# A change to a kernel

A Trainium2 kernel in Tile. Each change is traced through the code before it is run; then its result is given, and at the end why.

## The inputs

From the reference program:

~~~python
D_MODEL = 1024
BATCH = 1
SEQ = 256
DEPTH = 4
GRID_W = 64
CTX_LEN = 256
N_MIXERS = 3
D_FF = 4 * D_MODEL
RMS_EPS = 1e-6
ROPE_BASE = 10000.0
Q_BLOCK = 128
FOURIER_GROUPS = 4
DIFF_HEADS = D_MODEL // 128
DIFF_HEAD_DIM = D_MODEL // (2 * DIFF_HEADS)
DIFF_V_DIM = 2 * DIFF_HEAD_DIM
MLA_HEADS = 16
MLA_NOPE_DIM = 64
MLA_ROPE_DIM = 32
MLA_V_DIM = 64
MLA_Q_RANK = 256
MLA_KV_RANK = 128
MLA_DOWN = MLA_Q_RANK + MLA_KV_RANK + MLA_ROPE_DIM
N_FOURIER = (DEPTH + 2) // 3
N_DIFF = (DEPTH + 1) // 3
N_MLA = DEPTH // 3
DEPTH_2 = 1
N_META = 16
MIX_WIDTH = D_MODEL
POOL_WIDTH = MIX_WIDTH // 2
POOL_WINDOWS = (2, 4, 8, 16)
N_POOL_GROUPS = 4
POOL_GROUP = POOL_WIDTH // N_POOL_GROUPS
GLA_HEADS = 4
GLA_VDIM = MIX_WIDTH - POOL_WIDTH
GLA_HEAD_V = GLA_VDIM // GLA_HEADS
GLA_KDIM = GLA_VDIM // 2
GLA_HEAD_K = GLA_KDIM // GLA_HEADS
GATE_RANK = 16
GATE_NORMALIZER = 16.0
CHUNK = 64
N_GROUPS = 4
EXPERTS_PER_GROUP = 4
N_EXPERTS = N_GROUPS * EXPERTS_PER_GROUP
EPS = 1e-6
def setup_inputs(seed=0):
    out = dict(first_inputs(seed))
    for name, value in second_inputs(seed + 1).items():
        if name != "x":
            out[name + "_2"] = value
    return out
def setup_inputs(seed=0):
    import zlib
    import numpy as np
    out = dict(_drawn_inputs(seed))
    spreads = {}
    factors = {'diff_lambda_q1': 7.6,
     'diff_subln_g': 3.131,
     'mla_q_norm_g': 8.0,
     'mla_kv_norm_g': 8.0,
     'b_router_group_2': 21.829,
     'b_router_expert_2': 4.819}
    for name, (base, spread) in spreads.items():
        noise = np.random.default_rng([zlib.crc32(name.encode()), seed]).standard_normal(out[name].shape)
        drawn = base * np.exp(spread * noise) if base else spread * noise
        out[name] = __import__('jax').numpy.asarray(drawn.astype(out[name].dtype))
    for name, factor in factors.items():
        out[name] = (out[name] * factor).astype(out[name].dtype)
    return out
~~~

## The kernel

This version passes the check below. Parts that the changes do not touch are left out, as marked.

~~~python
import math
from collections import deque
from contextlib import ExitStack
from itertools import chain
import numpy as np
import concourse.bass as bass
import concourse.tile as tile
from concourse import mybir
from concourse.masks import make_identity
F32 = mybir.dt.float32
F32R = mybir.dt.float32r
I32 = mybir.dt.int32
# ... lines 13 to 16 left out
P = 128
D = 1024
NT = D // P
LAT = 256
# ... lines 21 to 27 left out
META = 16
MOD_STEP = 1024
MORE = 3
SEQ2 = META + LAT
# ... lines 32 to 35 left out
def _rows(w, kt):
    n = w.shape[1]
    return w.reshape(kt, P, n).transpose(1, 0, 2).reshape(P, kt * n)
def _cols(v):
    v = v.reshape(v.shape[:-1] + (v.shape[-1] // P, P))
# ... lines 41 to 130 left out
def _tables():
# ... lines 132 to 136 left out
    s0 = sin[:, :P].copy()
# ... lines 138 to 150 left out
    start = np.ones((P, SEQ2), np.float32)
# ... lines 152 to 159 left out
def prepare(i, stages=ALL):
    a = dict(_tables())
    x = np.concatenate([i["x"][0], i["ctx"][0]], axis=0)
    a["x0"] = _rows(x if stages[0] == 0 else x.T, x.shape[0] // P if stages[0] == 0 else NT)
# ... lines 164 to 168 left out
    a["g_last"] = _cols(np.stack([i["final_g"], i["norm_mix_w_2"][0]]))
# ... lines 170 to 195 left out
class Weights:
# ... lines 197 to 218 left out
    def piece(s):
# ... lines 220 to 228 left out
        hi, lo = s.hl[u]
        s.b.split(s.raw[u][:, c], hi[:, c], lo[:, c])
# ... lines 231 to 251 left out
class Builder:
    def __init__(s, ctx, tc, a, out, stages, dump):
        s.ctx, s.tc, s.nc, s.a, s.out, s.dump = ctx, tc, tc.nc, a, out, dump
        nc = s.nc
        s.fix = ctx.enter_context(tc.tile_pool(name="fix", bufs=1))
        s.ps = ctx.enter_context(tc.tile_pool(name="ps", bufs=1, space=PSUM))
# ... lines 258 to 265 left out
        if stages[0] > 0:
            for n, shape in (("mod_b", [P, 4, 48]), ("g_mix", [P, 4, NT]), ("g_mlp", [P, 4, NT]), ("g_last", [P, 2, NT])):
                setattr(s, n, s.const(n, shape))
# ... lines 269 to 278 left out
        s.hhi = s.fix.tile([P, NT, TOK + 2], F32R, name="hhi")
        s.hlo = s.fix.tile([P, NT, TOK + 2], F32R, name="hlo")
        s.scale = None
        s.csilu = s.fix.tile([P, 2 * NT + 30], F32, name="csilu")
        nc.vector.memset(s.csilu, 0.0)
        nc.scalar.activation(s.csilu[:, :2 * NT].rearrange("p (k r) -> p k r", r=2), s.cond, AF.Silu)
# ... lines 285 to 289 left out
    def const(s, name, shape, pool=None, dt=F32):
        t = (pool or s.fix).tile(shape, dt, name=f"c_{name}")
        v = t
        if len(shape) == 3:
            v = t.rearrange("p a b -> p (a b)")
        src = s.a[name]
        if len(src.shape) == 3:
# ... lines 297 to 300 left out
        return s.ps.tile([P, TOK], F32, name=name, tag=tag, bufs=BANKS[tag])
    def split(s, src, hi, lo):
        s.nc.scalar.copy(hi, src)
        return s.nc.vector.tensor_sub(lo, src, hi.bitcast(F32))
    def mm(s, out, terms, start=True, stop=True):
        n = len(terms)
        for i, (lh, ll, rh, rl) in enumerate(terms):
# ... lines 308 to 310 left out
            last = s.nc.tensor.matmul(out, lh, rl, start=False, stop=l)
        return last
    def streams(s, n):
        return [(r, slice(r * LAT, (r + 1) * LAT)) for r in range(n // LAT)]
    def sq_acc(s, src, q=0):
        n = src.shape[-1]
        k, acc, last = s.acc.get(q, (0, None, None))
        tag, bufs = ("acc", 2) if k == 0 else ("sq", 3)
        new = s.fix.tile([P, SEQ2], F32, name="sq", tag=tag, bufs=bufs)[:, :n]
# ... lines 320 to 324 left out
        else:
            last = new
        s.acc[q] = (k + 1, acc, last)
        if s.scale is not None:
            hi, lo, a = s.hhi[:, k, LAT:TOK], s.hlo[:, k, LAT:TOK], s.scale[:, k, 0:1]
            s.nc.scalar.activation(hi, src, AF.Copy, scale=a)
            s.nc.vector.scalar_tensor_tensor(lo, src, a, hi.bitcast(F32), op0=ALU.mult, op1=ALU.subtract)
    def row_rsqrt(s, accs, n, ch, name, tag="b"):
# ... lines 333 to 345 left out
        for t, k in toks:
            nc.tensor.matmul(r[:, t * P:t * P + k], rs[:k, t:t + 1].to_broadcast([k, P]), s.ident[:k, :k],
                             start=True, stop=True)
        return r
    def rsqrt(s, out, src, scale):
        nc, (p, w) = s.nc, src.shape
        v = s.fix.tile([P, 4], F32, name="rsv", tag="rsv", bufs=4)[:p, :w]
        q = s.fix.tile([P, 4], F32, name="rsq", tag="rsq", bufs=4)[:p, :w]
        nc.scalar.activation(q, src, AF.Sqrt, bias=s.eps[:p], scale=scale)
        nc.vector.tensor_scalar(v, src, scale, EPS, op0=ALU.mult, op1=ALU.add)
        nc.vector.reciprocal(q, q)
        nc.vector.tensor_mul(v, v, q)
        nc.vector.scalar_tensor_tensor(v, v, -0.5, q, op0=ALU.mult, op1=ALU.mult)
        nc.vector.scalar_tensor_tensor(out, v, 1.5, q, op0=ALU.add, op1=ALU.mult)
    def rstd(s, n, name, q=0):
        _, acc, last = s.acc.pop(q)
        return s.row_rsqrt([acc, last], n, D, name)
    def norm_h(s, q, a, b, name):
# ... lines 364 to 366 left out
        for ct in range(NT):
            u = s.fix.tile([P, LAT], F32, name="u", tag="u", bufs=3)
            hi, lo = s.hhi[:, ct, c], s.hlo[:, ct, c]
            nc.vector.scalar_tensor_tensor(u, s.x[:, ct, c], a[:, ct, q:q + 1], r[:, :LAT], op0=ALU.mult, op1=ALU.mult)
            nc.scalar.activation(hi, u, AF.Identity, bias=b[:, ct, q:q + 1])
            nc.vector.scalar_tensor_tensor(lo, u, b[:, ct, q:q + 1], hi.bitcast(F32), op0=ALU.add, op1=ALU.subtract)
# ... lines 373 to 376 left out
    def late_norm(s, l):
        b = s.modt[l][:, 24:32, 0:1].to_broadcast([P, NT, 2])
        s.split(b, s.hhi[:, :, TOK:], s.hlo[:, :, TOK:])
        s.scale = s.amod[l][:, 1]
        def after(q):
            s.scale, s.late = None, s.rstd(LAT, f"mlp{l}{q}", q)
        return after
    def mod_steps(s, l, pool, parts=((0, 1), (2, 3), (4, 5)), bufs=4):
# ... lines 385 to 394 left out
        for part in parts:
# ... lines 396 to 407 left out
            nc.scalar.copy(sb[:, :n], ps[:, :n])
# ... lines 409 to 415 left out
    def mod_rows(s, l, c, m, sb):
# ... lines 417 to 421 left out
        ct = slice(8 * c, 8 * c + 8 * m)
        nc.vector.tensor_add(s.modt[l][:, ct].rearrange("p (j q) x -> p j q x", j=4), v[:, :, :, 0:2],
                             s.mod_b[:, l, ct].rearrange("p (j q) -> p j q", j=4).unsqueeze(3).to_broadcast([P, 4, 2 * m, 2]))
        for k, g in ((1, s.g_mix), (4, s.g_mlp)):
            if c <= k < c + m:
                nc.vector.scalar_tensor_tensor(s.amod[l][:, k // 4], s.modt[l][:, 8 * k:8 * k + 8], 1.0,
                                               g[:, l, :].unsqueeze(2).to_broadcast([P, NT, 2]), op0=ALU.add, op1=ALU.mult)
    def mod_sums(s, l, pool, cs=(0, 1, 2), bufs=4):
# ... lines 430 to 440 left out
        for c in cs:
            streams = range(2 if l == 1 or (l == 2 and c == 0) else 1)
            acc = [pool.tile([P, 2048], F32, name=f"macc{l}_{c}{r}", tag=f"macc{r}", bufs=1) for r in streams]
            for kt in range(NT):
                for z in range(2):
                    w = raws.popleft()
                    for r in streams:
                        a, k = acc[r][:, z * UC:(z + 1) * UC], s.csilu[:, 2 * kt + r:2 * kt + r + 1]
                        if kt == 0:
                            with s.tc.issue_after(s.anchors[0]):
                                nc.scalar.activation(a, w, AF.Copy, scale=k)
                        else:
                            for h in range(0, UC, MOD_STEP):
                                v = slice(h, h + MOD_STEP)
                                with s.tc.issue_after(s.anchors[1]):
                                    nc.vector.scalar_tensor_tensor(a[:, v], w[:, v], k, a[:, v], op0=ALU.mult, op1=ALU.add)
                    load()
                    yield
            ps = s.bank(f"mod{l}_{c}", "a")
            for r in streams:
                for j in range(4):
                    nc.tensor.matmul(ps[32 * j:32 * j + 32, :], s.pick[:, 1 - r:33 - r], acc[r][:, j * TOK:(j + 1) * TOK],
                                     start=r == 0, stop=r == len(streams) - 1, skip_group_check=True)
            sb = s.fix.tile([P, TOK], F32, name=f"modsb{l}_{c}", tag="tmp", bufs=4)
            nc.scalar.copy(sb, ps)
            yield
            s.mod_rows(l, 2 * c, 2, sb)
            yield
    def residual(s, ct, ps, gates, streams, stats=True):
        for q, c in streams:
            s.nc.vector.scalar_tensor_tensor(s.x[:, ct, c], ps[:, c], gates[:, ct, q:q + 1], s.x[:, ct, c],
                                             op0=ALU.mult, op1=ALU.add)
            if stats:
                s.sq_acc(s.x[:, ct, c], q)
# ... lines 475 to 483 stand in the diff
        def part(ps, u, c, ks):
            s.mm(ps[:, c], [(u[0][:, k * P:(k + 1) * P], u[1][:, k * P:(k + 1) * P], hi[:, k, c], lo[:, k, c])
                            for k in ks], start=0 in ks, stop=NT - 1 in ks)
        if head:
            us = [s.w.take() for _ in range(head)]
            pss = [s.bank(f"gk{m}", "wwwaa"[m]) for m in range(head)]
            cols = [slice(0, w)] if late or together or n == LAT else [c for _, c in streams]
            for c in cols:
                for k in range(NT):
                    for m in range(head):
                        part(pss[m], us[m], c, [k])
                        if c is cols[-1] and k == NT - 1:
                            s.w.free()
                            evac(m, pss[m], streams)
                            s.w.tick()
        if n == LAT:
            tail = 0
        for m in range(head, mts - tail):
            u, ps = s.w.take(), s.bank(f"gk{m}", "w")
            part(ps, u, slice(0, w), range(NT))
            s.w.free()
            evac(m, ps, streams)
            s.w.tick()
        if tail:
            us = [s.w.take() for _ in range(tail)]
            for q, c in streams:
# ... lines 510 to 522 left out
    def mlp(s, l, n, filler, after):
# ... lines 524 to 526 left out
        with s.tc.tile_pool(name=f"mlp{l}", bufs=1) as ph:
            fill = filler(ph)
            hid = {}
            if n == LAT:
                rms = ph.tile([P, LAT], F32, name="rms")
                nc.vector.tensor_copy(rms, s.late[:, :LAT])
                src, w = [v[:, :, LAT:] for v in (s.hhi, s.hlo)], LAT + 2
            else:
                src = w = None
            def up(c):
                hid[c] = tuple(ph.tile([P, 4, n], F32R, name=f"hid{q}_{c}", tag=f"hid{q}", bufs=2)
                               for q in range(2))
                def evac(m, ps, _):
# ... lines 540 to 549 left out
                    s.anchors = nc.scalar.copy(hid[c][0][:, m], q[:, :n]).ins, nc.vector.tensor_sub(
                        hid[c][1][:, m], q[:, :n], hid[c][0][:, m].bitcast(F32)).ins
# ... lines 552 to 557 left out
            def down(c):
                hl = hid.pop(c)
                for z in range(4):
                    u = s.w.take()
                    for m in range(2):
# ... lines 563 to 566 left out
                        s.residual(2 * z + m, ps, gates, streams, stats=c == 7 and ("last" if l == 3 else True))
# ... lines 568 to 603 left out
    def biased(s, gb, gates):
        def evac(ct, ps, streams):
            for q, c in streams:
                t = s.fix.tile([P, LAT], F32, name="y", tag="u", bufs=3)
                s.nc.scalar.activation(t, ps[:, c], AF.Identity, bias=gb[:, ct, q:q + 1], scale=gates[:, ct, q:q + 1])
# ... lines 609 to 611 left out
    def fourier(s, l, n, fill):
        nc, j = s.nc, l // 3
        modt = s.modt[l]
        with s.tc.tile_pool(name=f"four{l}", bufs=1) as ph:
# ... lines 616 to 618 left out
            for name, w in (("dft_ch", 768), ("dft_seq", 1024)):
                raw = ph.tile([P, 1024], F32, name=f"raw_{name}", tag="rawtab", bufs=1)
                nc.sync.dma_start(raw[:, :w], s.a[name])
                hi = ph.tile([P, w], F32R, name=f"{name}_hi")
                lo = ph.tile([P, w], F32R, name=f"{name}_lo")
                s.split(raw[:, :w], hi, lo)
                tabs[name] = [t.rearrange("p (k c) -> p k c", k=2) for t in (hi, lo)]
# ... lines 626 to 632 left out
            def stage1(g):
                hi = ph.tile([P, nt, 258], F32R, name=f"abh{g}", tag="abh", bufs=2)
                lo = ph.tile([P, nt, 258], F32R, name=f"abl{g}", tag="abl", bufs=2)
                ab[g] = (hi, lo)
                for t in range(nt):
                    ps = s.bank(f"s1_{g}{t}", "a")
                    c = slice(t * P, (t + 1) * P)
                    s.mm(ps[:, :258], [(s.hhi[:, 2 * g + k, c], s.hlo[:, 2 * g + k, c], chh[:, k], chl[:, k])
                                       for k in range(2)])
                    s.split(ps[:, :258], hi[:, t], lo[:, t])
                    next(fill, None)
            def stage2(g):
                hi, lo = ab.pop(g)
                pp, pq = s.bank(f"p{g}", "w"), s.bank(f"q{g}", "w")
                for q, c in s.streams(n):
                    s.mm(pp[:, c], [(hi[:, 2 * q + t, 0:P], lo[:, 2 * q + t, 0:P], sqh[:, t, 0:256], sql[:, t, 0:256])
                                    for t in range(2)])
                for q, c in s.streams(n):
                    main = [(hi[:, 2 * q + t, P:256], lo[:, 2 * q + t, P:256], sqh[:, t, 256:512], sql[:, t, 256:512])
                            for t in range(2)]
                    s.mm(pq[:, c], main[:1], stop=False)
                    s.mm(pq[0:1, c], [(hi[:, 2 * q + t, 256:257], lo[:, 2 * q + t, 256:257], sqh[:, t, 0:256],
# ... lines 655 to 658 left out
                nc.scalar.copy(sp, pp[:, :n])
                nc.scalar.copy(sq, pq[:, :n])
                for k, (src, sc, other) in enumerate(((sq, 1, pp), (sp, 0, pq))):
                    f = s.fix.tile([P, TOK], F32, name="f", tag="tmp", bufs=4)
                    nc.vector.scalar_tensor_tensor(f[:, :n], src, m1[:, sc:sc + 1], other[:, :n],
                                                   op0=ALU.mult, op1=ALU.add)
                    s.split(f[:, :n], fhi[:, 2 * g + k], flo[:, 2 * g + k])
# ... lines 666 to 673 left out
            nc.vector.tensor_mul(gb, modt[:, 16:24, :], fb[:, j, :].unsqueeze(2).to_broadcast([P, NT, 2]))
            s.gemm_k8(n, s.biased(gb, modt[:, 16:24]), src=(fhi, flo), after=s.late_norm(l))
    def fourier_first(s):
        nc = s.nc
        H = P + 1
        with s.tc.tile_pool(name="first", bufs=1) as ph:
# ... lines 680 to 683 left out
            for name, w in (("dft_half", 516), ("dft_ch", 768)):
# ... lines 685 to 687 left out
                s.split(raw, *hl)
# ... lines 689 to 694 left out
            s.g_last = s.const("g_last", [P, 2, NT])
# ... lines 696 to 699 left out
            for t in range(4):
# ... lines 701 to 709 left out
                for u in (t - 1, t):
                    for z in range(2):
                        c = slice(z * TOK, (z + 1) * TOK)
                        q = s.fix.tile([P, TOK], F32, name="xn", tag="tmp", bufs=4)
                        nc.vector.tensor_scalar(q, xt[:, u, c], rs[:, u:u + 1], None, op0=ALU.mult)
                        s.split(q, s.hhi[:, 2 * u + z, :TOK], s.hlo[:, 2 * u + z, :TOK])
# ... lines 716 to 721 left out
            F = ph.tile([P, NT, 2, W], F32, name="F", tag="big")
            for ct in range(NT):
                z, c = ct // 4, slice(ct % 4 * P, (ct % 4 + 1) * P)
                for r in range(2):
                    ps = s.bank(f"sd{ct}{r}", "w")
                    s.mm(ps[:, :W], [(s.hhi[:, 4 * r + 2 * t + z, c], s.hlo[:, 4 * r + 2 * t + z, c], half[0][:, t],
                                      half[1][:, t]) for t in range(2)])
                    nc.scalar.copy(F[:, ct, r], ps[:, :W])
                next(fill)
            next(fill)
            with s.tc.issue_after(s.mod_dma.ins):
# ... lines 733 to 736 left out
            nc.vector.tensor_scalar(b16, modt[:, 0:8], 16.0, None, op0=ALU.mult)
# ... lines 738 to 740 left out
            s.split(c0, Fm[0][:, :, :, 0], Fm[1][:, :, :, 0])
            for ct in range(NT):
                for r in range(2):
                    hi, lo, v = (t[:, ct, r, 1:] for t in (*Fm, F))
                    a = s.amod[0][:, 0, ct, r:r + 1]
                    nc.scalar.activation(hi, v, AF.Copy, scale=a)
                    nc.vector.scalar_tensor_tensor(lo, v, a, hi.bitcast(F32), op0=ALU.mult, op1=ALU.subtract)
                if ct < 4:
                    next(fill)
            for g in range(4):
# ... lines 751 to 757 left out
                last = s.mm(vq[:, :, 0:P], [(ch[0][:, k, P:2 * P], ch[1][:, k, P:2 * P], Fm[0][:, 2 * g + k, :, H + 1:],
# ... lines 759 to 763 left out
                nc.scalar.activation(sp, vp, AF.Copy, scale=m1[:, 0:1])
                nc.scalar.copy(sq, vq)
                nc.scalar.copy(rp[:, :, 0:P - 1], vp[:, :, P - 1:0:-1])
                nc.scalar.activation(rsp[:, :, 0:P - 1], vp[:, :, P - 1:0:-1], AF.Copy, scale=m1[:, 0:1])
                on_act = nc.scalar.copy(rq[:, :, 0:P - 1], vq[:, :, P - 1:0:-1]).ins
# ... lines 769 to 771 left out
                stt(fa[:, :, 0:H], sq, m1[:, 1:2], vp, op0=ALU.mult, op1=ALU.add)
                nc.vector.tensor_add(fb_[:, :, 0:H], sp, vq)
                stt(fa[:, :, H:], rq[:, :, m], m1[:, 0:1], rp[:, :, m], op0=ALU.mult, op1=ALU.add)
                on_dve = stt(fb_[:, :, H:], rq[:, :, m], m1[:, 2:3], rsp[:, :, m], op0=ALU.mult, op1=ALU.add).ins
                for k, v in enumerate((fa, fb_)):
                    s.split(v.rearrange("p r k -> p (r k)"), s.hhi[:, 2 * g + k, :TOK], s.hlo[:, 2 * g + k, :TOK])
                with s.tc.issue_after(on_act), s.tc.issue_after(on_dve):
                    s.w.tick([1, 2, 2, 2][g])
                with s.tc.issue_after(last.ins):
# ... lines 781 to 783 left out
            nc.vector.tensor_mul(gb, modt[:, 16:24, :], fb[:, 0, :].unsqueeze(2).to_broadcast([P, NT, 2]))
# ... lines 785 to 791 left out
    def diff(s, l, n, fill):
# ... lines 793 to 796 left out
        with s.tc.tile_pool(name="diff", bufs=1) as ph:
# ... lines 798 to 807 left out
            nc.vector.tensor_scalar(subg, subg, 1 - LAM_INIT, None, op0=ALU.mult)
# ... lines 809 to 811 left out
            scale = 64 ** -0.5
            units = []
            def project_first():
                us = [s.w.take() for _ in range(3)]
                pss = [s.bank(f"pj0{q}", "w") for q in range(3)]
                for q, c in s.streams(TOK):
                    for k in range(NT):
                        for (wh, wl), ps in zip(us, pss):
                            s.mm(ps[:, c], [(wh[:, k * P:(k + 1) * P], wl[:, k * P:(k + 1) * P], s.hhi[:, k, c],
                                             s.hlo[:, k, c])], start=k == 0, stop=k == NT - 1)
                s.w.free(3)
                return pss
            def project(h, which, ps=None):
                if ps is None:
                    wh, wl = s.w.take()
                    ps = s.bank(f"pj{h}{which}", "w")
                    s.mm(ps, [(wh[:, k * P:(k + 1) * P], wl[:, k * P:(k + 1) * P], s.hhi[:, k, :TOK], s.hlo[:, k, :TOK])
# ... lines 829 to 831 left out
                if which == 0:
                    nc.scalar.activation(r, ps, AF.Copy, scale=scale)
                else:
                    nc.scalar.copy(r, ps)
# ... lines 836 to 839 left out
                hi, lo = qk[h, which] = tuple(ph.tile([P, TOK], F32R, name=f"qk{h}{which}{q}", tag=f"qk{which}{q}",
# ... lines 841 to 846 left out
                s.split(r, hi, lo)
                s.w.tick()
            def v_turn(h, r):
# ... lines 850 to 852 left out
                s.split(tp.rearrange("p (k e) -> p k e", k=4), *vt[h])
            def softmax(h, qt):
# ... lines 855 to 873 left out
                nc.vector.tensor_scalar(st[:, 2, 1], st[:, 2, 1], nlam, None, op0=ALU.mult)
                p = pp[h, qt] = ph.tile([P, nq, nk], F32, name=f"p{h}{qt}", tag=f"p{qt}", bufs=2)
                for z in range(nq):
                    nc.scalar.activation(e[1][:, z], e[1][:, z], AF.Copy, scale=st[:, 2, 1, z:z + 1])
                    nc.vector.scalar_tensor_tensor(p[:, z], e[0][:, z], st[:, 2, 0, z:z + 1], e[1][:, z],
                                                   op0=ALU.mult, op1=ALU.add)
            pt = {}
            def turn(h, qt):
# ... lines 882 to 885 left out
                hi, lo = pt[h, key]
                p = pp.pop((h, qt))
                tp = s.bank(f"tp{h}{qt}", "b")
                if qt < 2:
# ... lines 890 to 892 left out
                    s.split(tp.rearrange("p (k e) -> p k e", k=4), hi[:, :, c], lo[:, :, c])
                else:
# ... lines 895 to 898 left out
                    s.split(tp.rearrange("p (k e) -> p k e", k=2), hi, lo)
            def pv(h):
# ... lines 901 to 905 left out
                nc.scalar.copy(o[:, h], ps)
            rn = {}
            def rnorm(g, heads):
# ... lines 909 to 915 left out
                nc.scalar.activation(r[rows], ss[rows], AF.Sqrt, bias=s.eps[rows], scale=1.0 / P)
                nc.vector.reciprocal(r[rows], r[rows])
                rn[g] = tuple(ph.tile([P, TOK], F32R, name=f"rn{g}{q}", tag=f"rnp{q}", bufs=1) for q in range(2))
                s.split(r[rows], rn[g][0][rows], rn[g][1][rows])
            def normed(h, r=None):
                g, j = divmod(h, 4)
                if r is None:
                    r = s.bank(f"rb{h}", "b")
                    q = slice(32 * j, 32 * j + 32)
                    nc.tensor.matmul(r, s.thirty_r[q, :], rn[g][0][q], start=True, stop=False)
                    nc.tensor.matmul(r, s.thirty_r[q, :], rn[g][1][q], start=False, stop=True)
                t = s.fix.tile([P, TOK], F32, name="on", tag="tmp", bufs=4)
                nc.vector.scalar_tensor_tensor(t, o[:, h], subg, r, op0=ALU.mult, op1=ALU.mult)
                s.split(t, s.hhi[:, h, :TOK], s.hlo[:, h, :TOK])
# ... lines 930 to 935 left out
            for i in range(8 + 1):
# ... lines 937 to 944 left out
                if i == 7:
                    for h in range(0, 4):
                        normed(h)
# ... lines 948 to 951 left out
            for h in range(4, 7):
                normed(h)
            q = s.fix.tile([P, TOK], F32, name="osq", tag="tmp", bufs=4)
            nc.scalar.activation(q, o[:, 7], AF.Square)
            normed(7, s.row_rsqrt([q], TOK, P, "o7"))
            s.gemm_k8(n, lambda ct, ps, streams: s.residual(ct, ps, modt[:, 16:24], streams), head=5, tail=3,
                      after=s.norm_mlp(l), late=True)
    def mla(s, l, n, fill):
# ... lines 960 to 963 left out
        with s.tc.tile_pool(name="mla", bufs=1) as ph:
# ... lines 965 to 967 left out
            scale = 96 ** -0.5
# ... lines 969 to 972 left out
            def queries():
# ... lines 974 to 979 left out
                for q in range(2):
                    t = s.fix.tile([P, TOK], F32, name="cqn", tag="tmp", bufs=4)
                    nc.vector.scalar_tensor_tensor(t[:, :LAT], cq[:, q], gq[:, q:q + 1], rq[:, :LAT],
                                                   op0=ALU.mult, op1=ALU.mult)
                    s.split(t[:, :LAT], cqh[:, q], cql[:, q])
            for r, tk in s.streams(TOK):
                for k in range(NT):
                    for q, ((wh, wl), ps) in enumerate(zip(us, pss)):
                        if q >= 2 * r:
                            m = P if q < 3 else 64
                            c = slice(k * m, (k + 1) * m)
                            s.mm(ps[:m, tk], [(wh[:, c], wl[:, c], s.hhi[:, k, tk], s.hlo[:, k, tk])],
# ... lines 992 to 1002 left out
            nc.vector.scalar_tensor_tensor(t, ckv, gkv, rkv, op0=ALU.mult, op1=ALU.mult)
            kvh, kvl = (ph.tile([P, TOK], F32R, name=f"kv{q}") for q in range(2))
            on_act = nc.scalar.copy(kvh, t).ins
            on_dve = nc.vector.tensor_sub(kvl, t, kvh.bitcast(F32)).ins
# ... lines 1007 to 1010 left out
            with s.tc.issue_after(on_act):
                nc.scalar.copy(kr[0:64], pss[3][0:64])
# ... lines 1013 to 1016 left out
            s.split(kr[0:64], *(k[0:64] for k in keys[0][1]))
            def same(b, j):
                for q, copy in enumerate((nc.vector.tensor_copy, nc.scalar.copy)):
                    copy(keys[b][j][q][ropes[j]], keys[0][1][q][0:64].bitcast(F32))
            same(0, 0)
            ws, vs, qs, pp, pt = {}, {}, {}, {}, {}
            def values(g):
                wh, wl = ws["kv"] = s.w.take()
                vs[g] = v = s.x[:, g % 2 * 4:g % 2 * 4 + 4, LAT:]
                for k in range(0, 4, 2):
# ... lines 1027 to 1030 left out
                    nc.scalar.copy(v[:, k:k + 2], ps.rearrange("p (z c) -> p z c", z=2))
# ... lines 1032 to 1042 left out
            def key(h):
# ... lines 1044 to 1047 left out
                for z in range(2):
                    hi, lo = keys[h // 2 % 2][z]
                    s.split(ps[parts[z]], hi[parts[z]], lo[parts[z]])
            def query(h):
# ... lines 1052 to 1058 left out
                nc.scalar.activation(q32, ps, AF.Copy, scale=scale)
# ... lines 1060 to 1063 left out
                s.split(q32, *qp)
# ... lines 1065 to 1076 left out
            def turn(h, qt):
# ... lines 1078 to 1083 left out
                (nc.scalar.copy if qt == 1 else nc.vector.tensor_copy)(
                    pt[h][:, :, qt * P:(qt + 1) * P], tp.rearrange("p (k e) -> p k e", k=4))
            sums = ph.tile([P, 2, 16], F32, name="sums")
            def pv(h):
# ... lines 1088 to 1095 left out
                nc.scalar.copy(o32, ps[:, :LAT])
# ... lines 1097 to 1099 left out
                rx = ph.tile([P, 4, 64], F32, name="rx", tag="rx", bufs=2)
                nc.vector.tensor_copy(rx, rs.rearrange("p a b -> p (a b)").unsqueeze(2).to_broadcast([P, 4, 64]))
                for qt in range(2):
                    nc.tensor.matmul(r[:, qt * P:(qt + 1) * P], rx[:, 2 * qt:2 * qt + 2].rearrange("p a b -> p (a b)"),
                                     s.ident, start=True, stop=True)
                nc.vector.tensor_mul(o32, o32, r[:, :LAT])
                s.split(o32, s.hhi[:, h // 2, :LAT], s.hlo[:, h // 2, :LAT])
# ... lines 1107 to 1133 left out
    def meta_tokens(s):
# ... lines 1135 to 1137 left out
        acc = meta[:, 3 * P:3 * P + META]
        meta = meta[:, :P]
        nc.sync.dma_start(meta, s.a["meta"])
        meta = meta.rearrange("p (c t) -> p c t", c=NT)
        nc.scalar.activation(sq, meta, AF.Square)
        nc.vector.reduce_sum(acc, sq.rearrange("p c t -> p t c"), axis=AX.X)
        r = s.row_rsqrt([acc], META, D, "meta")
        nc.vector.tensor_mul(meta, meta, s.g_last[:, 1].unsqueeze(2).to_broadcast([P, NT, META]))
        nc.vector.tensor_mul(meta, meta, r[:, :META].unsqueeze(1).to_broadcast([P, NT, META]))
        s.split(meta, s.hhi[:, :, :META], s.hlo[:, :, :META])
    def mix_second(s, ph, h, g, r_ffn):
        nc = s.nc
        s.yhi = ph.tile([P, NT, LAT], F32R, name="yhi")
        s.ylo = ph.tile([P, NT, LAT], F32R, name="ylo")
        st = s.bank("st_mix2", "b")
        sums = [s.acc.pop(q) for q in range(2)]
        for t in range(2):
            for q, (_, acc, last) in enumerate(sums):
                for i, a in enumerate((acc, last)):
                    c = 4 * t + 2 * q
                    nc.tensor.matmul(st[:, c:c + 2], a[:, t * P:(t + 1) * P], s.ones[:, 0:2], start=i == 0, stop=i == 1)
        stv = st[:, 0:8].rearrange("p (t q r) -> p q t r", t=2, q=2)[:, :, :, 0]
        rs = s.fix.tile([P, 4], F32, name="rs_mix2", tag="rs", bufs=4)
        v = s.fix.tile([P, 4], F32, name="v_mix2", tag="rs", bufs=4)
        s.rsqrt(rs[:, 0:2], stv[:, 0], 1.0 / D)
        nc.vector.tensor_mul(v[:, 0:2], rs[:, 0:2], rs[:, 0:2])
        nc.vector.tensor_mul(v[:, 0:2], v[:, 0:2], stv[:, 1])
        s.rsqrt(rs[:, 2:4], v[:, 0:2], 1.0 / D)
        nc.vector.tensor_mul(rs[:, 2:4], rs[:, 2:4], rs[:, 0:2])
        r = s.bank("r_mix2", "b")
# ... lines 1168 to 1178 stand in the diff
                for q in range(4):
                    nc.tensor.transpose(tp[:, q * P:(q + 1) * P], s.x[:, 4 * z + q, LAT + t * P:LAT + (t + 1) * P], s.ident)
                nc.scalar.activation(h[t][:, z * 512:(z + 1) * 512], tp, AF.Copy, scale=rs[:, t:t + 1])
        with s.tc.tile_pool(name="mixers", bufs=1) as mx:
            s.mixers(mx)
        return s.out_second(h, g, r_ffn)
    def out_second(s, h, g, rs):
        nc = s.nc
        n = [[v[:, 4 * t:4 * t + 4, LAT:TOK] for v in (s.hhi, s.hlo)] for t in range(2)]
        ss = s.fix.tile([P, 4], F32, name="ss", tag="rs", bufs=4)
        nT = {}
        def finish(t, z, ps):
            c = slice(z * 512, (z + 1) * 512)
            nc.vector.tensor_add(h[t][:, c], h[t][:, c], ps)
            tp = s.bank(f"nT{t}{z}", "b")
            for k in range(4):
                nc.tensor.transpose(tp[:, k * P:(k + 1) * P], h[t][:, z * 512 + k * P:z * 512 + (k + 1) * P], s.ident)
            nT[t, z] = q = s.fix.tile([P, TOK], F32, name="nT", tag="tmp", bufs=4)
            j = s.fix.tile([P, TOK], F32, name="sqr", tag="tmp", bufs=4)
            acc = ss[:, 2 * z + t:2 * z + t + 1]
            if t and z:
                nc.vector.scalar_tensor_tensor(j, h[t][:, c], 1.0, h[t][:, c], op0=ALU.mult, op1=ALU.mult, accum_out=acc)
            for k in range(4):
                nc.scalar.activation(q[:, k * P:(k + 1) * P], tp[:, k * P:(k + 1) * P], AF.Copy, scale=s.gT[:, 4 * z + k:4 * z + k + 1])
            if not (t and z):
                nc.scalar.activation(j, h[t][:, c], AF.Square, accum_out=acc)
        def spread(t, z):
            s.split(nT[t, z].rearrange("p (k t) -> p k t", k=4), s.hhi[:, 4 * z:4 * z + 4, t * P:(t + 1) * P],
                    s.hlo[:, 4 * z:4 * z + 4, t * P:(t + 1) * P])
# ... lines 1208 to 1212 left out
        def by_token(t, z):
            q = s.fix.tile([P, TOK], F32, name="n", tag="tmp", bufs=4)
            nc.vector.tensor_mul(q, h[t][:, z * 512:(z + 1) * 512], g[:, z * 512:(z + 1) * 512])
            s.split(q.rearrange("p (a b) -> p a b", a=2), *(v[:, 2 * z:2 * z + 2] for v in n[t]))
# ... lines 1217 to 1244 left out
    def ffn_second(s, mo, h, rs, lg, n, later):
        nc = s.nc
        perm, comb, large = s.route(mo, lg, rs, later)
        s.experts(mo, perm, comb, large, rs, n, h)
        g = s.const("g_out", [P, D], mo)
        ss = mo.tile([P, 4], F32, name="ss_out")
        halves = [(z, t, h[t][:, z * 512:(z + 1) * 512]) for z in range(2) for t in range(2)]
        for z, t, v in halves:
            j = s.fix.tile([P, TOK], F32, name="sqr", tag="tmp", bufs=4)
            acc = ss[:, 2 * z + t:2 * z + t + 1]
            if z + t < 2:
                nc.scalar.activation(j, v, AF.Square, accum_out=acc)
            else:
                nc.vector.scalar_tensor_tensor(j, v, 1.0, v, op0=ALU.mult, op1=ALU.mult, accum_out=acc)
        nc.vector.tensor_add(ss[:, 0:2], ss[:, 0:2], ss[:, 2:4])
        r = mo.tile([P, 2], F32, name="r_out")
        s.rsqrt(r, ss[:, 0:2], 1.0 / D)
        for z, t, v in halves:
            c = slice(z * 512, (z + 1) * 512)
            nc.vector.scalar_tensor_tensor(v, v, r[:, t:t + 1], g[:, c], op0=ALU.mult, op1=ALU.mult)
            nc.sync.dma_start(s.out[t * P:(t + 1) * P, c], v)
    def mixers(s, mx):
        nc = s.nc
        new = lambda shape, name, dt=F32, **k: mx.tile(shape, dt, name=name, **k)
        gup = s.const("gate_up", [16, 256], mx)
        gb = s.const("gate_b", [P, 2], mx)
        glag = s.const("gla_g", [P, 1], mx)
        pools = s.const("pool_s", [P, 4], mx)
# ... lines 1273 to 1285 stand in the diff
        e3 = new([P, 3, 2, SEQ2], "e3", tag="e3")
        eb, enb, ke = (e3[:, k] for k in range(3))
        def gates():
            z, t = enb, eb
            for i in range(2):
                ps = s.bank(f"gate{i}", "b")
                nc.tensor.matmul(ps[:, :SEQ2], gup[:, i * P:(i + 1) * P], glr, start=True, stop=True)
                nc.scalar.activation(z[:, i], ps[:, :SEQ2], AF.Identity, bias=gb[:, i:i + 1])
            nc.scalar.activation(t, z, AF.Abs)
            nc.scalar.activation(t, t, AF.Exp, scale=-1.0)
            nc.scalar.activation(t, t, AF.Ln, bias=1.0)
            nc.vector.scalar_tensor_tensor(z, z, 0.0, t, op0=ALU.min, op1=ALU.subtract)
            for i in range(2):
                nc.vector.tensor_tensor_scan(b[:, i], cstart, z[:, i], 0.0, ALU.mult, ALU.add)
            nc.vector.tensor_scalar(bl[:, :, 0:1], b[:, :, 15:16], 1.0 / 16, None, op0=ALU.mult)
            ends = b[:, :, x].rearrange("p a (c t) -> p a c t", c=4)[:, :, :, 63]
            nc.vector.tensor_scalar(bl[:, :, 1:5], ends, 1.0 / 16, None, op0=ALU.mult)
            nc.scalar.activation(eb, b, AF.Exp, scale=1.0 / 16)
            nc.scalar.activation(enb, b, AF.Exp, scale=-1.0 / 16)
            nc.scalar.activation(dec, bl, AF.Exp)
            for i in range(2):
                c0 = 0
                for c, c1 in enumerate(CHUNK_ENDS[:4]):
# ... lines 1309 to 1314 stand in the diff
            s.mm(ps[:, :SEQ2], [(wh[:, k * P:(k + 1) * P], wl[:, k * P:(k + 1) * P], s.hhi[:, k, :SEQ2],
                                 s.hlo[:, k, :SEQ2]) for k in range(NT)])
            s.w.free()
            return ps
        v = new([P, 2, 512], "v")
        vm = new([16, 512], "vm")
        def turn(src, j, dst, dstm):
            c = slice(j * P, (j + 1) * P)
            tp = s.bank(f"t2_{j}", "b")
            nc.tensor.transpose(tp[:16, 0:P], src[:, 0:16], s.ident)
            for t in range(2):
                nc.tensor.transpose(tp[:, (t + 1) * P:(t + 2) * P], src[:, META + t * P:META + (t + 1) * P], s.ident)
            nc.scalar.copy(dstm[:, c], tp[:16, 0:P])
            nc.scalar.copy(dst[:, :, c], tp[:, P:3 * P].rearrange("p (t e) -> p t e", t=2))
        vs = []
        for j in range(4):
            ps = tile8(j)
# ... lines 1332 to 1338 stand in the diff
                turn(vs[j - 1], j - 1, v, vm)
        kt = new([P, 2, LAT], "kt")
        kend = new([P, 2, SEQ2], "kend")
        qz = new([P, 4, LAT], "qz")
        nc.gpsimd.memset(qz, 0.0)
        nc.gpsimd.memset(kend[:, :, 208:], 0.0)
        sc = new([P, 4, 2, P], "sc")
        nc.gpsimd.memset(sc, 0.0)
        for i in range(2):
            ps = tile8(4 + i)
            nc.vector.tensor_mul(kt[:, i], ps[:, x], enb[:, i, x])
            nc.vector.tensor_mul(kend[:, i, 0:208], ps[:, 0:208], ke[:, i, 0:208])
            s.w.tick()
        turn(vs[3], 3, v, vm)
        for i in range(2):
            ps = tile8(6 + i)
            for j in range(2):
                r = slice(64 * j, 64 * j + 64)
                nc.vector.scalar_tensor_tensor(qz[r, 2 * i + j], ps[r, x], 0.125, eb[r, i, x],
                                               op0=ALU.mult, op1=ALU.mult)
            s.w.tick()
        ket = new([P, 2, LAT], "ket")
        kem = new([16, SEQ2], "kem", tag="glr")
# ... lines 1362 to 1368 stand in the diff
                nxt = new([P, SEQ2], "pw", tag="pw", bufs=2)
                nc.vector.tensor_add(nxt[:, 2 * w - 1:], cur[:, 2 * w - 1:], cur[:, w - 1:SEQ2 - w])
                cur, w = nxt, 2 * w
            t = s.fix.tile([P, TOK], F32, name="pm", tag="tmp", bufs=4)
            nc.vector.scalar_tensor_tensor(t[:, :LAT], cur[:, x], 1.0 / w, u[:, x], op0=ALU.mult, op1=ALU.subtract)
            pm = tuple(new([P, LAT], f"pm{q}", F32R, tag=f"pm{q}", bufs=4) for q in range(2))
            s.split(t[:, :LAT], *pm)
            return pm
        pms = [pooled(0)]
        for i in range(2):
            turn(kend[:, i], i, ket, kem)
        for i in range(2):
            ps = s.bank(f"sc{i}", "a")
            for t in range(2):
                c = slice(t * P, (t + 1) * P)
                for j in range(2):
                    q = (2 * j + t) * P
                    nc.tensor.matmul(ps[:, q:q + P], kt[:, i, c], qz[:, 2 * i + j, c], start=True, stop=True)
            nc.vector.copy_predicated(sc[:, 2 * i:2 * i + 2].rearrange("p a b c -> p (a b) c"),
                                      causal.unsqueeze(1).to_broadcast([P, 4, P]), ps.rearrange("p (a c) -> p a c", a=4))
        pms.append(pooled(1))
        st = new([P, 2, 4, P], "st")
        for q, (rows, src, vals) in enumerate(((slice(0, 16), kem, vm), (slice(0, 64), ket[:, 0], v[:, 0]),
                                               (slice(64, P), ket[:, 0], v[:, 0]), (slice(0, 64), ket[:, 1], v[:, 1]))):
            ps = s.bank(f"ds{q}", "a")
            for h in range(4):
                i, j = divmod(h, 2)
                nc.tensor.matmul(ps[64 * j:64 * j + 64, i * P:(i + 1) * P], src[rows, h * 64:(h + 1) * 64],
                                 vals[rows, h * P:(h + 1) * P], start=True, stop=True, skip_group_check=True)
            for i in range(2):
# ... lines 1399 to 1401 left out
                else:
                    nc.vector.scalar_tensor_tensor(st[:, i, q], st[:, i, q - 1], dec[:, i, q:q + 1], pi,
                                                   op0=ALU.mult, op1=ALU.add)
        pms.append(pooled(2))
        o7 = new([P, 3 * 2 * SEQ2], "o2", tag="e3")[:, :6 * LAT].rearrange("p (a b) -> p a b", a=6)
        o, rn = o7[:, 0:4], o7[:, 4]
        for h in range(4):
            ps = s.bank(f"o2_{h}", "a")
            for t in range(2):
                c = slice(t * P, (t + 1) * P)
                nc.tensor.matmul(ps[:, c], v[:, t, h * P:(h + 1) * P], sc[:, h, t], start=True, stop=False)
                for n in (2 * t, 2 * t + 1):
                    c = slice(64 * n, 64 * n + 64)
                    nc.tensor.matmul(ps[:, c], st[:, h // 2, n], qz[:, h, c], start=False, stop=n % 2 == 1)
            nc.scalar.copy(o[:, h], ps[:, :LAT])
        pms.append(pooled(3))
        ss = s.bank("ss2", "b")
        for h in range(4):
            q = s.fix.tile([P, TOK], F32, name="osq", tag="tmp", bufs=4)
            nc.scalar.activation(q[:, :LAT], o[:, h], AF.Square)
            nc.tensor.matmul(ss[32 * h:32 * h + 32, :LAT], s.ones, q[:, :LAT], start=True, stop=True,
                             skip_group_check=True)
        nc.scalar.activation(rn, ss[:, :LAT], AF.Sqrt, bias=s.eps, scale=1.0 / P)
        nc.vector.reciprocal(rn, rn)
        rnh, rnl = (new([P, LAT], f"rn2{q}", F32R) for q in range(2))
        s.split(rn, rnh, rnl)
        wh, wl = s.w.take()
        for g in range(4):
            c = slice(g * P, (g + 1) * P)
            ps = s.bank(f"pool{g}", "w")
            s.mm(ps[:, :LAT], [(wh[:, c], wl[:, c], *pms[g])])
            t = s.fix.tile([P, TOK], F32, name="py", tag="tmp", bufs=4)
            nc.scalar.activation(t[:, :LAT], ps[:, :LAT], AF.Copy, scale=pools[:, g:g + 1])
            s.split(t[:, :LAT], s.yhi[:, g], s.ylo[:, g])
        s.w.free()
# ... lines 1437 to 1443 stand in the diff
            nc.tensor.matmul(r[:, :LAT], s.thirty_r[q, :], rnh[q], start=True, stop=False)
            nc.tensor.matmul(r[:, :LAT], s.thirty_r[q, :], rnl[q], start=False, stop=True)
            t = s.fix.tile([P, TOK], F32, name="on", tag="tmp", bufs=4)
            nc.vector.scalar_tensor_tensor(t[:, :LAT], o[:, h], glag, r[:, :LAT], op0=ALU.mult, op1=ALU.mult)
            nc.vector.tensor_mul(t[:, :LAT], t[:, :LAT], silu[:, h])
            s.split(t[:, :LAT], s.yhi[:, 4 + h], s.ylo[:, 4 + h])
        with s.tc.issue_after(last):
            s.warm_sqrt()
    def first_of_max(s, pool, sel, val, mx, name):
        nc, n = s.nc, val.shape[1]
        nc.vector.tensor_tensor(sel, val, mx.unsqueeze(2).to_broadcast([P, n, 4]), op=ALU.is_equal)
        top = pool.tile([P, n], F32, name=f"top_{name}")
        nc.vector.tensor_mul(sel, sel, s.four.unsqueeze(1).to_broadcast([P, n, 4]))
        nc.vector.reduce_max(top, sel, axis=AX.X)
        nc.vector.tensor_tensor(sel, sel, top.unsqueeze(2).to_broadcast([P, n, 4]), op=ALU.is_equal)
    def route(s, mo, lg_ps, rs, later):
        nc = s.nc
        rb = s.const("route_b", [P, 20], mo)
        iota = s.const("iota", [P, P], mo)
        s.four = s.const("four", [P, 4], mo)
        upto = s.const("upto", [P, P], mo)
        group_row = s.const("group_row", [1, 4], mo)
        ones = mo.tile([P, P], F32, name="ones128")
        nc.vector.memset(ones, 1.0)
        new = lambda shape, name: mo.tile([P] + shape, F32, name=name)
        s.w.widen([s.x[:, 2 * k:2 * k + 2].rearrange("p a b -> p (a b)") for k in range(4)] +
                  [mo.tile([P, UC], F32, name=f"more{k}") for k in range(MORE)])
# ... lines 1471 to 1474 left out
        for t in range(2):
            nc.vector.scalar_tensor_tensor(lg[:, t], lg_ps[:, t * 20:(t + 1) * 20], rs[:, t:t + 1], rb,
                                           op0=ALU.mult, op1=ALU.add)
# ... lines 1478 to 1481 left out
        ps = s.bank("rank", "b")
# ... lines 1483 to 1486 left out
        nc.vector.scalar_tensor_tensor(size, ps[:, 8:12], 8.0, s.four, op0=ALU.mult, op1=ALU.add)
        nc.vector.reduce_max(most, size, axis=AX.X)
        nc.vector.scalar_tensor_tensor(t4[0:1, 0], size[0:1], most[0:1], group_row, op0=ALU.is_equal, op1=ALU.mult,
                                       accum_out=t4[0:1, 1, 0:1])
        found = nc.vector.tensor_copy(at[:, 0:1], t4[0:1, 1, 0:1]).ins
        regs, top = [], P * EXPERT_UNITS // 4 * 3
        base = len(s.w.widths) * P
        def add(e, lo, hi):
            for q in range(lo, hi):
# ... lines 1496 to 1506 left out
        with s.tc.issue_after(found):
# ... lines 1508 to 1514 left out
            nc.vector.tensor_scalar(flat[:, 5:16:5], first[:, 1:4], -1.0, 1.0, op0=ALU.mult, op1=ALU.add)
# ... lines 1516 to 1529 left out
    def slots(s, mo, gs, gl, el, mx, place, ps, upto, ones, iota, rs):
        nc = s.nc
        new = lambda shape, name: mo.tile([P] + shape, F32, name=name)
# ... lines 1533 to 1537 left out
        nc.vector.tensor_sub(ex, gl, mx.unsqueeze(2).to_broadcast([P, 2, 4]))
        nc.scalar.activation(ex, ex, AF.Exp)
        sel, t4 = new([2, 4], "sel"), new([2, 4], "t4")
        nc.vector.tensor_mul(pick, el, gs.unsqueeze(3).to_broadcast([P, 2, 4, 4]))
# ... lines 1542 to 1545 left out
        nc.vector.scalar_tensor_tensor(t4, o1, -1e30, sel, op0=ALU.mult, op1=ALU.add)
# ... lines 1547 to 1558 left out
        nc.vector.tensor_mul(o1, o1, w1.unsqueeze(2).to_broadcast([P, 2, 4]))
        nc.vector.tensor_mul(o2, o2, w2.unsqueeze(2).to_broadcast([P, 2, 4]))
        comb = new([2, 5], "comb")
        nc.vector.tensor_add(comb[:, :, 0:4], o1, o2)
        nc.vector.tensor_copy(comb[:, :, 4:5], rs.unsqueeze(2))
# ... lines 1564 to 1566 left out
        nc.vector.tensor_mul(pick[:, :, 0:3], place[:, 1:4].unsqueeze(1).to_broadcast([P, 2, 3, 4]),
                             tmp.unsqueeze(2).to_broadcast([P, 2, 3, 4]))
        nc.vector.reduce_sum(slot, pick[:, :, 0:3], axis=AX.X)
        for t in range(2):
            nc.vector.tensor_tensor(perm[t], iota.unsqueeze(1).to_broadcast([P, 3, P]),
                                    slot[:, t].unsqueeze(2).to_broadcast([P, 3, P]), op=ALU.is_equal)
        nc.vector.tensor_mul(in0, gs, place[:, 0:1].to_broadcast([P, 2, 4]))
        nc.vector.reduce_sum(big[:, :, 0], in0, axis=AX.X)
        end = nc.vector.tensor_mul(o1, comb[:, :, 0:4], big.to_broadcast([P, 2, 4])).ins
        return (perm, comb, o1), end
    def experts(s, mo, perm, comb, large, rs, n, h):
        nc, w = s.nc, s.w
        tile = lambda shape, name, dt=F32R, bufs=1: mo.tile(shape, dt, name=name, tag=name, bufs=bufs)
# ... lines 1580 to 1582 left out
        tokens = lambda b: ((s.hhi, s.hlo), slice(b * P, b * P + P)) if b < 2 else (small, slice(b * P - LAT, b * P - P))
        cw = tile([P, 3, 5], "cw", F32)
        back = tile([P, 3, LAT], "back")
        def gather(ct):
# ... lines 1587 to 1591 left out
            s.split(ps[:, :3 * P], small[0][:, ct], small[1][:, ct])
        def slots():
# ... lines 1594 to 1599 left out
            for z in range(2):
# ... lines 1601 to 1604 left out
                nc.scalar.copy(back[:, 2 * z:2 * z + m], tp[:, :m * LAT].rearrange("p (g t) -> p g t", t=LAT))
        def up(e):
# ... lines 1607 to 1615 left out
            for b, ps in zip(blocks(e), pss):
                a = s.fix.tile([P, LAT], F32, name="sg", tag="u", bufs=3)
                last = nc.scalar.activation(a, ps[:, :LAT], AF.Silu, scale=rs[:, b:b + 1] if e < 4 else cw[:, b - 2, 4:5])
                if e == 15:
                    with s.tc.issue_after(last.ins):
                        s.warm_sqrt()
                c = (large[:, b] if e < 4 else cw[:, b - 2])[:, e % 4:e % 4 + 1]
                nc.vector.scalar_tensor_tensor(a, a, c, ps[:, LAT:], op0=ALU.mult, op1=ALU.mult)
# ... lines 1624 to 1627 left out
                s.split(tp[:, :LAT], *hid[e, b])
        def down(e):
# ... lines 1630 to 1632 left out
            def product(b, z, k, u):
                hi, lo = hid[e, b]
                c = slice(z * 512, (z + 1) * 512)
                s.mm(ys[b][z], [(hi[:, k * P:(k + 1) * P], lo[:, k * P:(k + 1) * P], u[0][:, c], u[1][:, c])],
# ... lines 1637 to 1652 left out
            for z in range(2):
# ... lines 1654 to 1660 left out
                s.split(ys[b][z], *y)
# ... lines 1662 to 1719 left out
def kernel(**inputs):
# ... lines 1721 to 1724 left out
    aps = {k: nc.dram_tensor(k, v.shape, mybir.dt.from_np(v.dtype), kind="ExternalInput").ap() for k, v in a.items()}
# ... lines 1726 to 1730 left out
~~~

## The check

Each version is built for the chip and then run in the instruction-level simulator with its race detector on. The run must end, and the outputs must be finite and agree with the reference within bounds. A version can fail by a data race, a semaphore race, a deadlock, NaN or inf, wrong values, a read of memory that it has not written, or a refusal by the build. The simulator fills memory that was never written with NaN and refuses most reads of bytes that still belong to an earlier tile. Tile gives a tile its slot at its first write; tiles of one tag take their slots in the order in which the code first writes them, while other ready work may be reordered; a deadlock over slots is found when the kernel is built. The race detector takes semaphore waits and drains, with what follows from them, as order. Queue order serves between TensorE's matmuls and transposes, except in the row-tile case below; on another engine it does not order a compute instruction's write after an earlier compute instruction's read, whatever the distance. It also counts as data races, when nothing orders them, two engines on one PSUM bank and 32-partition quadrant, reads included; two matmuls from different row tiles of one tiling mode into one bank and quadrant; and two Pool instructions in which different Q7 cores both read or both write the same 16 partitions, the cores being counted from each operand's start partition. A wait on an engine's compute instruction covers its earlier compute instructions. Most reads of SBUF or PSUM bytes last written under another tensor's name are refused, padding included.

## Change 1, to the kernel above

~~~diff
--- before.py
+++ after.py
@@ -475,9 +475,12 @@
                 if stats == "last":
                     s.gain_last(ct)
     def gain_last(s, ct):
-        v = s.x[:, ct, LAT:]
+        v, hi, lo = s.x[:, ct, LAT:], s.hhi[:, ct, META:SEQ2], s.hlo[:, ct, META:SEQ2]
         s.nc.scalar.activation(v, s.x[:, ct, :LAT], AF.Copy, scale=s.g_last[:, 0, ct:ct + 1])
         s.sq_acc(v, 1)
+        g = s.g_last[:, 1, ct:ct + 1]
+        s.nc.scalar.activation(hi, v, AF.Copy, scale=g)
+        s.nc.vector.scalar_tensor_tensor(lo, v, g, hi.bitcast(F32), op0=ALU.mult, op1=ALU.subtract)
     def gemm_k8(s, n, evac, mts=8, head=3, tail=0, src=None, after=None, late=False, together=False, w=None):
         hi, lo = src or (s.hhi, s.hlo)
         streams, w = s.streams(n), w or n
@@ -1168,11 +1171,8 @@
         for t in range(2):
             nc.tensor.matmul(r[:, t * P:(t + 1) * P], rs[:, 2 + t:3 + t].to_broadcast([P, P]), s.ident,
                              start=True, stop=True)
-        for ct in range(NT):
-            t = s.fix.tile([P, LAT], F32, name="u2", tag="u", bufs=3)
-            nc.vector.scalar_tensor_tensor(t, s.x[:, ct, LAT:], s.g_last[:, 1, ct:ct + 1], r[:, :LAT],
-                                           op0=ALU.mult, op1=ALU.mult)
-            s.split(t, s.hhi[:, ct, META:SEQ2], s.hlo[:, ct, META:SEQ2])
+        s.rx = s.x[:, 0, :LAT]
+        nc.vector.tensor_copy(s.rx, r[:, :LAT])
         for t in range(2):
             for z in range(2):
                 tp = s.bank(f"ht{t}{z}", "b")
@@ -1273,13 +1273,16 @@
         cstart = s.const("chunk_start", [P, SEQ2], mx)
         causal = s.const("causal", [P, P], mx, I32)
         x = slice(META, SEQ2)
+        def normed(dst, ps):
+            nc.vector.tensor_mul(dst[:, x], ps[:, x], s.rx[:ps.shape[0]])
+            nc.vector.tensor_copy(dst[:, :META], ps[:, :META])
         wh, wl = s.w.take()
         ps = s.bank("glr", "w")
         s.mm(ps[:16, :SEQ2], [(wh[:, k * 16:(k + 1) * 16], wl[:, k * 16:(k + 1) * 16], s.hhi[:, k, :SEQ2],
                                s.hlo[:, k, :SEQ2]) for k in range(NT)])
         s.w.free()
         glr = new([16, SEQ2], "glr", tag="glr")
-        nc.scalar.copy(glr, ps[:16, :SEQ2])
+        normed(glr, ps[:16])
         b = new([P, 2, SEQ2], "b")
         bl = new([P, 2, 5], "bl")
         dec = new([P, 2, 5], "dec")
@@ -1309,6 +1312,8 @@
                     nc.scalar.activation(ke[:, i, c0:c1 + 1], b[:, i, c0:c1 + 1], AF.Exp, scale=-1.0 / 16,
                                          bias=bl[:, i, c:c + 1])
                     c0 = c1 + 1
+            e = e3.rearrange("p a b c -> p (a b) c")[:, :, x]
+            nc.vector.tensor_mul(e, e, s.rx.unsqueeze(1).to_broadcast([P, 6, LAT]))
         def tile8(m):
             wh, wl = s.w.take()
             ps = s.bank(f"win{m}", "w")
@@ -1332,7 +1337,7 @@
             if j == 0:
                 gates()
             t = s.fix.tile([P, TOK], F32, name="v32", tag="tmp", bufs=4)
-            nc.vector.tensor_copy(t[:, :SEQ2], ps[:, :SEQ2])
+            normed(t, ps)
             vs.append(t)
             s.w.tick()
             if j > 0:
@@ -1362,7 +1367,7 @@
         def pooled(g):
             ps = tile8(8 + g)
             u = new([P, SEQ2], "pu", tag="pu", bufs=1)
-            nc.scalar.copy(u, ps[:, :SEQ2])
+            normed(u, ps)
             s.w.tick()
             w, cur = 1, u
             while w < 2 << g:
@@ -1437,7 +1442,8 @@
         silu = new([P, 4, LAT], "silu")
         for h in range(4):
             ps = tile8(12 + h)
-            last = nc.scalar.activation(silu[:, h], ps[:, x], AF.Silu).ins
+            nc.vector.tensor_mul(silu[:, h], ps[:, x], s.rx)
+            last = nc.scalar.activation(silu[:, h], silu[:, h], AF.Silu).ins
             s.w.tick()
             r = s.bank(f"rb2_{h}", "b")
             q = slice(32 * h, 32 * h + 32)
~~~

### Trace

1. The diff, hunk by hunk.
 - `gain_last` also writes `s.hhi[:, ct, 16:272]` and `s.hlo[:, ct, 16:272]`, by ScalarE and VectorE.
 - `mix_second` drops the eight `u2` tiles (tag "u") and their splits, and adds `s.rx = s.x[:, 0, :LAT]`, filled from PSUM bank `r`.
 - `mixers` gains `normed`, used for `glr` [16, 272].
 - `gates` multiplies columns 16:272 of all six rows of `e3` by `s.rx`.
 - The `v32` tiles and `pooled`'s `u` go through `normed`.
 - `silu` becomes a VectorE multiply followed by an in-place ScalarE Silu.

2. The algebra. Before, the second block's input was x·g·r for latent tokens, with r one value per token. The projections contract over channels, so r factors out of every output column.
 - Meta columns 0:16 are written fully normalised by `meta_tokens`, and `normed` copies `ps[:, :META]` unscaled.
 - Values, pool inputs and `glr` are scaled before any nonlinearity. `silu` is scaled before Silu.
 - Keys and queries get r through `enb`, `ke` and `eb`: `kt` uses `enb[:, i, x]`, `kend` uses `ke[:, i, 0:208]`, `qz` uses `eb[r, i, x]`.
 Each of the 16 `tile8` outputs is scaled once, so the algebra holds.

3. Does `gain_last` overwrite operands still needed? In the last MLP, `src` is `v[:, :, LAT:]`, columns 256 to 513 of `hhi`/`hlo`. The new write covers 16 to 271, so columns 256 to 271 overlap. `gain_last` runs only with `stats=c == 7 and ("last" if l == 3 else True)`, inside `down(7)`, which pops `hid[7]`, so `up(7)` has already been traced. Tile records the write after the read on the same tile, and the wait follows. The driver loop of `mlp` is left out, but `hid.pop(c)` cannot run before `up(c)` stored it. One chunk's `up` after 7 does not exist in an order that ends with `c == 7`.

4. Could something clobber the early values before `mixers` reads them? `sq_acc` writes `hhi[:, k, LAT:TOK]` only while `s.scale is not None`, and `late_norm`'s `after` sets `s.scale, s.late = None, ...` before the MLP, which reads `s.late`. `meta_tokens` writes columns `:META` only. The `out_second` writes come after `s.mixers(mx)`. No printed line disturbs columns 16:272.

5. New operands in `gain_last`. `g = s.g_last[:, 1, ct:ct + 1]` is a [P, 1] fp32 pointer scalar in a constant already used as such by the removed code. `hi` is an F32R slice and `lo` is computed from `v`, `g` and `hi.bitcast(F32)`, all starting at partition 0. The Trainium skill's VectorE page holds two SBUF inputs hazardous when they start in different quadrants; these start in the same one.

6. Is `s.rx` a safe home? It is `s.x[:, 0, :LAT]`. Its last earlier reader is `gain_last(0)`, through `s.x[:, ct, :LAT]`. The transposes in `mix_second` read `LAT + t * P` onwards, so columns 256 to 511. The later use is `s.w.widen([s.x[:, 2 * k:2 * k + 2]...` in `route`, after the mixers. Could `h` live there? `widen` takes all eight rows of `s.x` while `h` is still needed by `ffn_second`, so `h` is elsewhere. The bytes carry the one name `s.x`.

7. `normed` shapes: for `glr`, `ps[:16]` gives `ps.shape[0]` = 16 and `s.rx[:16]` is [16, 256], matching `dst[:, 16:272]`. One PSUM tensor input per VectorE instruction, as the PSUM page requires. For `t`, [P, 512], columns 0:272 are filled, and `turn` reads 0:16, 16:144 and 144:272. `u` is 272 wide and wholly filled. `silu` in place is a tracked dependency between two engines.

8. The `e3` multiply:
 `e = e3.rearrange("p a b c -> p (a b) c")[:, :, x]`
 `nc.vector.tensor_mul(e, e, s.rx.unsqueeze(1).to_broadcast([P, 6, LAT]))`
 Shapes: six rows of 272, slice 16:272, giving [P, 6, 256] against the broadcast [P, 6, 256]. That is legal. Now, who wrote those bytes? Rows 0, 1 are `eb`, rows 2, 3 `enb`, rows 4, 5 `ke`.
 - `nc.scalar.activation(eb, b, AF.Exp, ...)` fills rows 0 and 1, all 272 columns.
 - `nc.scalar.activation(enb, b, AF.Exp, ...)` fills rows 2 and 3 in full.
 - `ke` is written only in `for c, c1 in enumerate(CHUNK_ENDS[:4])`, as `ke[:, i, c0:c1 + 1]`, then `c0 = c1 + 1`.

9. What does that loop cover? The line defining `CHUNK_ENDS` is left out, but its values follow from the uses. `bl[:, :, 0:1]` is taken from `b[:, :, 15:16]`, the meta end. `bl[:, :, 1:5]` is taken from element 63 of each 64-chunk of `x`, so columns 79, 143, 207, 271. The bias for chunk c is `bl[:, i, c:c + 1]`, so c = 0 pairs with end 15. By hand for i = 0: c = 0 writes 0:16, c = 1 writes 16:80, c = 2 writes 80:144, c = 3 writes 144:208. The last chunk is never decayed forward, so it is not computed. The consumer agrees: `kend[:, i, 0:208]` reads only 0:208, and `nc.gpsimd.memset(kend[:, :, 208:], 0.0)` fills the rest by hand.

10. So columns 208 to 271 of rows 4 and 5 have no writer. Is there any other write to `e3` before the multiply? `z, t = enb, eb` touch rows 0 to 3 only. The printed code from `e3 = new(...)` to the multiply holds no memset of `ke`, and `e3` is the first tile of tag "e3" in a freshly opened pool "mixers"; `o2` takes the tag later. The multiply reads 2 × 64 columns per partition that this tile never wrote: NaN fill, or bytes last written by an earlier tile.

11. Does it matter that the products there are unused? `kend` ignores them, so no wrong number would reach an output. But the check refuses the read itself, and it occurs on every schedule, in `gates()`, called once at j = 0.

12. Remaining places. `kt`, `qz` and `kend` read `e3` after the multiply in code order, since `gates()` runs at j = 0 and keys start at `tile8(4)`, so dependencies cover them. The dropped "u" tiles only relieve that tag. No further fault is seen.

13. Weighing: the relocated normalisation is algebraically sound and the `hhi` overlap is ordered. The certain fault is the multiply over all of `e3[..., 16:272]`, which reads `ke` columns 208:272 that nothing writes. The forecast is a refused read of unwritten or foreign bytes; a NaN report from the same read is the less likely label.

Verdict before the run: it reads memory that it has not written, or goes out of bounds (chance of passing: 4 in 100).

### Result

The version read memory that it had not written, or went out of bounds.

~~~text
RuntimeError: Attempt to read data for sbuf tensor e3_17808 (id: 2386) accessed memory that's potentially conflicting with
  - abl2_14598 (line 638, 
~~~

## Trying a fix

Steps 8 to 10 found this fault. The refused read of `e3_17808` (id 2386) is the multiply over `ke` columns 208:272; those bytes conflict with `abl2_14598`, the `lo` tile of `stage1(2)`. The message is cut after "line 638". The multiply must stop at column 208 for `ke`.

~~~diff
--- before.py
+++ after.py
@@ -1313,6 +1313,8 @@
                                          bias=bl[:, i, c:c + 1])
                     c0 = c1 + 1
-            e = e3.rearrange("p a b c -> p (a b) c")[:, :, x]
-            nc.vector.tensor_mul(e, e, s.rx.unsqueeze(1).to_broadcast([P, 6, LAT]))
+            e = e3.rearrange("p a b c -> p (a b) c")
+            for r0, r1, end in ((0, 4, SEQ2), (4, 6, 208)):
+                part = e[:, r0:r1, META:end]
+                nc.vector.tensor_mul(part, part, s.rx[:, :end - META].unsqueeze(1).to_broadcast([P, r1 - r0, end - META]))
         def tile8(m):
             wh, wl = s.w.take()
~~~

Rows 0 to 3 are written in full and keep all 256 latent columns; rows 4 and 5 are scaled over 192 columns, 16 to 207, which the `ke` loop writes and `kend` reads. Every consumed factor is still scaled once. The patch adds one VectorE instruction and no tile. The remaining risk is a second fault hidden until now, in the early `hhi` writes or the life of `s.rx` across left-out lines; the printed lines show none. Chance of passing: 85 in 100.

The patched version passed the check.

The run confirms the cure: without the read of `ke` columns 208:272 the check passes (the patched version was not run on a chip). All latent columns of the factors that `kt`, `kend` and `qz` take are still scaled (`kend` also takes the meta columns 0 to 15, which need no scaling), so no part of the change is given up; one multiply becomes two. The pass does not show which left-out line, if any, sets 208; that bound rests on the printed `kend` lines. No other printed place needs the same mend.

## Why change 1 failed

The rule is the check's: most reads of bytes that still belong to an earlier tile are refused, this multiply's among them, whether or not the result is used. Before the change no operation read all six rows of `e3` at once: `ke` was read only as `ke[:, i, 0:208]`, inside what its loop had filled.

By the code a chip would not give wrong numbers: the stray products land in place in `ke` columns 208 on, and `kend` takes only 0 to 207 and is zeroed from 208 by `memset` (not run).

The trace in hindsight. The forecast was right by the right cause. Step 9 decided it, and step 10 set its result against the slice 16:272; both hold. Step 9 rests on the left-out `CHUNK_ENDS`, inferred from `ends` and from `kend[:, i, 0:208]`; the failing message and the pass of the patched version with its bound of 208 agree with it. Step 3 leaned on the left-out `mlp` driver loop, and step 6 inferred where `h` lives. Step 10 left open "NaN fill, or bytes last written by an earlier tile"; the message settles it as an earlier tile. The patched version keeps the moved normalisation, the `s.rx` home and the `hhi` overlap, so those were not faults under the check.

To carry over. When separate uses of a packed tile are merged into one operation over all its rows, check each row's written column range against the new slice, especially rows that a loop fills only as far as their later reader needs.
